# A change to a kernel

A Trainium2 kernel in Tile. Each change is traced through the code before it is run; then its result is given, and at the end why.

## The inputs

From the reference program:

~~~python
D_MODEL = 1024
BATCH = 1
SEQ = 256
DEPTH = 2
N_MIXERS = 2
CONV_WIDTH = 3
ATTN_GROUPS = ((128, 1), (512, 4), (2048, 16))
N_GROUPS = len(ATTN_GROUPS)
HEADS_PER_GROUP = 5
HEAD_DIM = 64
ATTN_WIDTH = N_GROUPS * HEADS_PER_GROUP * HEAD_DIM
ROPE_THETA = 10000.0
D_FF = 2816
N_EXPERTS = 8
TOP_K = 2
D_FF_EXPERT = 2816
RMS_EPS = 1e-6
N_EVEN = (DEPTH + 1) // 2
N_ODD = DEPTH // 2
kernel_name = "hybrid_conv_dilated_attn_moe_adaln"
_drawn_inputs = setup_inputs
def setup_inputs(seed: int = 0) -> dict:
    key = jax.random.key(seed)
    ks = jax.random.split(key, 20)
    D, F, FE, E = D_MODEL, D_FF, D_FF_EXPERT, N_EXPERTS
    def w(k, shape, fan_in, scale=1.0):
        return jax.random.normal(k, shape, jnp.float32) * (scale * fan_in ** -0.5)
    offsets = jax.random.randint(ks[2], (BATCH, 1), 0, 1024, dtype=jnp.int32)
    return {
        "x": jax.random.normal(ks[0], (BATCH, SEQ, D), jnp.float32),
        "c": jax.random.normal(ks[1], (BATCH, D), jnp.float32),
        "positions": offsets + jnp.arange(SEQ, dtype=jnp.int32)[None, :],
        "mod_w": w(ks[3], (DEPTH, 2, D, 3 * D), D, 0.5),
        "mod_b": 0.02 * jax.random.normal(ks[4], (DEPTH, 2, 3 * D), jnp.float32),
        "norm_g": 1.0 + 0.05 * jax.random.normal(ks[5], (DEPTH, 2, D), jnp.float32),
        "conv_w_in": w(ks[6], (N_EVEN, D, 3 * D), D),
        "conv_w": w(ks[7], (N_EVEN, CONV_WIDTH, D), CONV_WIDTH),
        "conv_w_out": w(ks[8], (N_EVEN, D, D), D),
        "ffn_w_gate": w(ks[9], (N_EVEN, D, F), D),
        "ffn_w_up": w(ks[10], (N_EVEN, D, F), D),
        "ffn_w_down": w(ks[11], (N_EVEN, F, D), F),
        "attn_w_qkv": w(ks[12], (N_ODD, D, 3 * ATTN_WIDTH), D),
        "attn_w_o": w(ks[13], (N_ODD, ATTN_WIDTH, D), ATTN_WIDTH),
        "router_w": w(ks[14], (N_ODD, D, E), D),
        "moe_w_gate": w(ks[15], (N_ODD, E, D, FE), D),
        "moe_w_up": w(ks[16], (N_ODD, E, D, FE), D),
        "moe_w_down": w(ks[17], (N_ODD, E, FE, D), FE),
        "final_g": 1.0 + 0.05 * jax.random.normal(ks[18], (D,), jnp.float32),
    }
def setup_inputs(seed=0):
    import zlib
    import numpy as np
    out = dict(_drawn_inputs(seed))
    spreads = {}
    factors = {}
    for name, (base, spread) in spreads.items():
        noise = np.random.default_rng([zlib.crc32(name.encode()), seed]).standard_normal(out[name].shape)
        drawn = base * np.exp(spread * noise) if base else spread * noise
        out[name] = __import__('jax').numpy.asarray(drawn.astype(out[name].dtype))
    for name, factor in factors.items():
        out[name] = (out[name] * factor).astype(out[name].dtype)
    return out
~~~

## The kernel

This version passes the check below. Parts that the changes do not touch are left out, as marked.

~~~python
from collections import deque
from contextlib import ExitStack
import numpy as np
import concourse.bass as bass
import concourse.tile as tile
from concourse import mybir
from concourse._compat import with_exitstack
F32 = mybir.dt.float32
F32R = mybir.dt.float32r
BF16 = mybir.dt.bfloat16
I32 = mybir.dt.int32
AF = mybir.ActivationFunctionType
OP = mybir.AluOpType
AX = mybir.AxisListType
P = 128
D = 1024
S = 256
NT = S // P
KT = D // P
FF = 2816
NE = 8
NH = 15
HPG = 5
HD = 64
AW = NH * HD
EPS = 1e-6
PIECES = [(c, min(512, FF - c)) for c in range(0, FF, 512)]
MAGIC = 12582912.0
NEG = -1.0e30
N_RAW = 5
N_SPLIT = 3
def turn_pieces():
    whole = int("28BE60DB9391054A7F09D5F47D4D377036D8A5664F10E4107F9458EAF7AEF158", 16)
    bits = [(whole >> (256 - 2 - 12 * (j + 1))) & 0xFFF for j in range(4)]
    return [float(np.float32(b * 2.0 ** (-2 - 12 * (j + 1)))) for j, b in enumerate(bits)]
@with_exitstack
def trunk_kernel(ctx: ExitStack, tc: tile.TileContext, a, out):
    nc = tc.nc
    ve, sc, pe, gp = nc.vector, nc.scalar, nc.tensor, nc.gpsimd
    cst = ctx.enter_context(tc.tile_pool(name="cst", bufs=1))
    pers = ctx.enter_context(tc.tile_pool(name="pers", bufs=1))
    ring = ctx.enter_context(tc.tile_pool(name="ring", bufs=2 * N_SPLIT))
    psum = ctx.enter_context(tc.tile_pool(name="psum", bufs=1, space=bass.MemoryType.PSUM))
    ctx.enter_context(tc.manual_schedule())
    def f32(ap):
        return ap.bitcast(F32)
    def mm_tile():
        return psum.tile([P, 1024], F32, name="mm", tag="mm", bufs=3)
    def tp_tile():
        return psum.tile([P, 512], F32, name="tp", tag="tp", bufs=2)
    def mm(o, l, r, start, stop):
        pe.matmul(o, l, r, start=start, stop=stop, skip_group_check=True)
    conv = ExitStack()
    early = conv.enter_context(tc.tile_pool(name="conv", bufs=1))
    cin = cst.tile([P, KT], F32, name="cin")
    nc.sync.dma_start(cin, a["c"].rearrange("b (p k) -> (b p) k", p=P))
    x = pers.tile([P, NT, D], F32, name="x")
    x_in = a["x"].rearrange("b (i p) d -> p (b i) d", p=P)
    cw_rows = cst.tile([24, P], F32, name="cw_rows")
    pos_i = cst.tile([P, NT], I32, name="pos_i")
    inv_f = cst.tile([P, 32], F32, name="inv_f")
    dif = cst.tile([P, P], F32, name="dif")
    gp.iota(dif, pattern=[[1, P]], base=0, channel_multiplier=-1, allow_small_or_imprecise_dtypes=True)
    ones = cst.tile([P, P], F32, name="ones")
    gp.memset(ones, 1.0)
    mhalf = cst.tile([P, P], F32, name="mhalf")
    gp.memset(mhalf, -0.5)
    eps = cst.tile([P, 1], F32, name="eps")
    gp.memset(eps, EPS)
    ident = cst.tile([P, P], F32, name="ident")
    ve.tensor_scalar(ident, dif, 0.0, None, op0=OP.is_equal)
    csil = cst.tile([P, KT], F32, name="csil")
    sc.activation(csil, cin, AF.Silu)
    cb = early.tile([P, KT, 32], F32, name="cb")
    ve.tensor_copy(cb, csil[:, :, None].to_broadcast([P, KT, 32]))
    pick = [early.tile([P, P], F32, name=f"pick{n}") for n in range(3)]
    for n, (first, value) in enumerate(((0, 1.0), (64, 1.0), (64, -0.5))):
        gp.memset(pick[n], 0.0)
        for r in (first, first + 32):
            gp.memset(pick[n][r:r + 1], value)
    warm = cst.tile([P, 1], F32, name="warm")
    sc.activation(warm, eps, AF.Sqrt)
    class Unit:
        def __init__(self, half):
            self.half = half
            self.tiles = []
        def at(self, c0, cw, n=P):
            h, c0 = divmod(c0, self.half)
            assert c0 + cw <= self.half
            return tuple(t[:n, c0:c0 + cw] for t in self.tiles[h])
    class Stream:
        def __init__(self):
            self.items = deque()
            self.ready = deque()
            self.held = deque()
            self.slots = deque((ring, f"raw{n}", False) for n in range(N_RAW))
            self.late = deque()
        def add_slot(self, pool, tag, once=False):
            self.slots.append((pool, tag, once))
        def add_w(self, load, half, parts):
            self.items.append(("w", load, (half, parts)))
        def add_m(self, load, use):
            self.items.append(("m", load, use))
        def add_p(self, load, use):
            self.items.append(("p", load, use))
        def add_stop(self):
            self.items.append(("stop", None, None))
        def go(self):
            assert self.items[0][0] == "stop"
            self.items.popleft()
        def step(self, lo=True):
            kind, load, more = self.items.popleft()
            pool, tag, once = self.slots.popleft()
            if not once:
                self.slots.append((pool, tag, once))
            while any(callable(u) and u.tag == tag for u in self.ready):
                self.use_next()
            raw = pool.tile([P, 2048], F32, name="raw", tag=tag, bufs=1)
            load(raw)
            if kind == "m":
                more(raw)
                return
            if kind == "p":
                def use():
                    more(raw)
                use.tag = tag
                self.ready.append(use)
                return
            half, parts = more
            u = Unit(half)
            self.ready.append(u)
            for n, c0, c1 in parts:
                hi = ring.tile([P, 1024], F32R, name="whi", tag="whi")
                lo_ = ring.tile([P, 1024], F32R, name="wlo", tag="wlo")
                u.tiles.append((hi, lo_))
                sc.activation(hi[:n, :c1 - c0], raw[:n, c0:c1], AF.Copy)
                self.late.append((raw[:n, c0:c1], hi[:n, :c1 - c0], lo_[:n, :c1 - c0]))
            if lo:
                self.finish()
        def finish(self):
            while self.late:
                raw, hi, lo = self.late.popleft()
                ve.tensor_sub(lo, raw, f32(hi))
        def use_next(self):
            for n, u in enumerate(self.ready):
                if callable(u):
                    del self.ready[n]
                    u()
                    return
        def room(self):
            if not self.items or self.items[0][0] == "stop":
                return False
            kind, _, more = self.items[0]
            n = len(more[1]) if kind == "w" else 0 if kind == "p" else 2
            return n + sum(len(u.tiles) for q in (self.ready, self.held) for u in q if not callable(u)) <= 2 * N_SPLIT
        def topup(self, most=99):
            n = len(self.ready)
            while self.room() and len(self.ready) - n < most:
                self.step()
        def get(self, most=99):
            while True:
                while not self.ready:
                    self.step()
                u = self.ready.popleft()
                if not callable(u):
                    break
                u()
            self.held.append(u)
            self.topup(most)
            return u
        def done(self, most=99):
            self.held.popleft()
            self.topup(most)
    st = Stream()
    def add_unit(w, k0, nk, c0, cw):
        def load(raw):
            nc.sync.dma_start(raw[:, :nk * cw].rearrange("p (k n) -> p k n", k=nk),
                              w[k0 * P:(k0 + nk) * P, c0:c0 + cw].rearrange("(k p) n -> p k n", p=P))
        n = nk * cw
        half = n // 2 if n > 1024 else n
        st.add_w(load, half, [(P, c, c + half) for c in range(0, n, half)])
    class Mod:
        def __init__(self, n):
            self.l, self.j = divmod(n, 2)
            self.w = a["mod_w"][self.l, self.j].rearrange("(p k) n -> p k n", p=P)
            self.b = a["mod_b"][self.l, self.j]
        def start_pe(self, pool, cols):
            self.acc = pool.tile([P, 512], F32, name="macc", bufs=2)
            gp.memset(self.acc, 0.0)
            for n, c0 in enumerate(cols):
                nc.sync.dma_start(self.acc[64 * n:64 * n + 1], self.b[c0:c0 + 512].rearrange("(o n) -> o n", o=1))
        def add_pe(self, cols, q):
            def load(raw):
                for n, c0 in enumerate(cols):
                    nc.sync.dma_start(raw.rearrange("p (k s n) -> p k s n", k=2, s=2)[:, :, n, :],
                                      self.w[:, 2 * q:2 * q + 2, c0:c0 + 512])
            def use(raw):
                if q == 0:
                    self.sums = tp_tile() if (self.l, self.j) == (0, 0) else mm_tile()[:, :512]
                r = raw.rearrange("p (k s n) -> p k s n", k=2, s=2)
                for kk in range(2):
                    for n in range(2):
                        g = 32 * (2 * n + kk)
                        mm(self.sums[g:g + 32], cb[:, 2 * q + kk], r[:, kk, n], q == 0, q == 3)
                if q == 3:
                    ve.tensor_add(self.acc, self.acc, self.sums)
                    self.summed = True
            st.add_p(load, use)
        def start_ab(self):
            self.acc_ab = pers.tile([P, 2, 2, 512], F32, name="acc_ab")
            gp.memset(self.acc_ab, 0.0)
            for n in range(2):
                gp.dma_start(self.acc_ab[0:1, :, n], self.b[n * D:(n + 1) * D].rearrange("(o h n) -> o h n", o=1, h=2))
        def start_rows(self, dma=gp):
            self.A = pers.tile([P, D], F32, name="rowA")
            dma.dma_start(self.A[0:1], a["norm_g"][self.l, self.j].rearrange("(o n) -> o n", o=1))
            self.gb = pers.tile([P, D], F32, name="gb")
            gp.partition_broadcast(self.gb, self.A[0:1], channels=P)
            self.B = pers.tile([P, D], F32, name="rowB")
        def start_g(self):
            self.acc_g = pers.tile([P, D], F32, name="acc_g")
            gp.memset(self.acc_g, 0.0)
            gp.dma_start(self.acc_g[0:1], self.b[2 * D:3 * D].rearrange("(o n) -> o n", o=1))
        def add_ab(self, h, q):
            def load(raw):
                for s in range(2):
                    c0 = s * D + h * 512
                    nc.sync.dma_start(raw.rearrange("p (k s n) -> p k s n", k=2, s=2)[:, :, s, :],
                                      self.w[:, 2 * q:2 * q + 2, c0:c0 + 512])
            def use(raw):
                r = raw.rearrange("p (k s n) -> p k s n", k=2, s=2)
                for kk in range(2):
                    acc = self.acc_ab[:, h]
                    ve.scalar_tensor_tensor(acc, r[:, kk], csil[:, 2 * q + kk:2 * q + kk + 1], acc,
                                            op0=OP.mult, op1=OP.add)
            st.add_m(load, use)
        def add_g(self, q):
            def load(raw):
                nc.sync.dma_start(raw.rearrange("p (k n) -> p k n", k=2),
                                  self.w[:, 2 * q:2 * q + 2, 2 * D:3 * D])
            def use(raw):
                r = raw.rearrange("p (k n) -> p k n", k=2)
                for kk in range(2):
                    ve.scalar_tensor_tensor(self.acc_g, r[:, kk], csil[:, 2 * q + kk:2 * q + kk + 1], self.acc_g,
                                            op0=OP.mult, op1=OP.add)
            st.add_m(load, use)
        summed = False
        def rows_ab(self, h):
            c = slice(h * 512, h * 512 + 512)
            p1, p0 = tp_tile(), tp_tile()
            if self.summed:
                mm(p1, pick[2], self.acc, True, True)
                mm(p0, pick[0], self.acc, True, True)
            else:
                mm(p1, mhalf, self.acc_ab[:, h, 1], True, True)
                mm(p0, ones, self.acc_ab[:, h, 0], True, True)
            sc.activation(self.B[:, c], p0, AF.Copy)
            ve.scalar_tensor_tensor(self.A[:, c], p1, -0.5, self.gb[:, c], op0=OP.add, op1=OP.mult)
        def rows_g(self, hs=(0, 1)):
            if hs[0] == 0:
                self.G = pers.tile([P, D], F32, name="rowG")
            for h in hs:
                c = slice(h * 512, h * 512 + 512)
                p0 = tp_tile()
                mm(p0, ones, self.acc_g[:, c], True, True)
                sc.activation(self.G[:, c], p0, AF.Copy)
    mods = [Mod(s) for s in range(4)]
    def plan(units, extra):
        n, m, k = len(units), len(extra), 0
        for i, u in enumerate(units):
            u()
            while k < m and k * n < (i + 1) * m:
                extra[k]()
                k += 1
    def unit(*args):
        return lambda: add_unit(*args)
    def mod_ab(n, hs):
        return [lambda h=h, q=q: mods[n].add_ab(h, q) for h in hs for q in range(4)]
    def mod_g(n):
        return [lambda q=q: mods[n].add_g(q) for q in range(4)]
    w_in, w_out = a["conv_w_in"][0], a["conv_w_out"][0]
    COLS = (D, 2 * D, 0)
    def mod_pe(n, *cols):
        return [lambda q=q: mods[n].add_pe(cols, q) for q in range(4)]
    def in_order(*units):
        for u in units:
            u()
    def in_unit(n, kh, col):
        return unit(w_in, 4 * kh, 4, COLS[n] + 512 * col, 512)
    in_order(*mod_pe(0, 0, D))
    ps = mod_pe(0, 512, D + 512)
    in_order(in_unit(0, 0, 0), ps[0], in_unit(1, 0, 0), *ps[1:], in_unit(2, 0, 0))
    st.add_stop()
    ws = [in_unit(n, 1, 0) for n in range(3)] + [in_unit(n, kh, 1) for n in range(3) for kh in range(2)]
    ms = mod_g(0) + mod_ab(1, (0,))
    for w in ws:
        in_order(w, *ms[:1])
        ms = ms[1:]
    for q in range(4):
        add_unit(w_out, 2 * q, 2, 0, D)
    in_order(*mod_pe(1, 512, D + 512))
    def swiglu_units(wg, wu):
        us = []
        for c0, cw in PIECES:
            for w in (wg, wu):
                nk = 2048 // cw
                us += [unit(w, k0, nk, c0, cw) for k0 in range(0, KT, nk)]
        return us
    def ffn_order(us):
        return [us[0], us[2], us[1], us[3]] + us[4:]
    def down_units(wd):
        return [unit(wd, 2 * q, 2, 0, D) for q in range(FF // 256)]
    units = ffn_order(swiglu_units(a["ffn_w_gate"][0], a["ffn_w_up"][0]))
    plan(units[:3], [])
    plan(units[3:15], mod_g(1) + mod_ab(2, (0, 1)))
    plan(units[15:16], [])
    units = units[16:] + down_units(a["ffn_w_down"][0])
    plan(units[:-4], mod_g(2) + mod_ab(3, (0,)))
    plan(units[-4:], [])
    w_qkv, w_o = a["attn_w_qkv"][0], a["attn_w_o"][0]
    QKV = [(AW, 512), (AW + 512, 448), (0, 512), (512, 448), (2 * AW, 512), (2 * AW + 512, 448)]
    units = [unit(w_qkv, 4 * kh, 4, c0, cw) for c0, cw in QKV for kh in range(2)]
    plan(units[:2], [])
    plan(units[2:], mod_ab(3, (1,)) + mod_g(3))
    for q in range(3):
        add_unit(w_o, 2 * q, 2, 0, D)
    def load_last(raw):
        nc.sync.dma_start(raw[:, :D], w_o[6 * P:7 * P, :])
        nc.sync.dma_start(raw[:HD, D:], w_o[7 * P:AW, :])
    st.add_w(load_last, D, [(P, 0, D), (HD, D, 2 * D)])
    for e in range(NE):
        units = swiglu_units(a["moe_w_gate"][0, e], a["moe_w_up"][0, e])
        if e < NE - 1:
            units += down_units(a["moe_w_down"][0, e])
        else:
            units += [unit(a["moe_w_down"][0, e], k, min(4, FF // P - k), h * 512, 512)
                      for h in range(2) for k in range(0, FF // P, 4)]
        for u in units:
            u()
    ss = {}
    def square_sum(i, h):
        if h == 0:
            ss[i] = pers.tile([P, 2], F32, name="ss", bufs=4)
        scr = pers.tile([P, 512], F32, name="scr", tag="rtmp", bufs=3)
        sc.activation(scr, x[:, i, h * 512:h * 512 + 512], AF.Square, accum_out=ss[i][:, h:h + 1])
    def rstd_of(i):
        v = pers.tile([P, 1], F32, name="var", bufs=2)
        ve.tensor_scalar(v, ss[i][:, 0:1], ss[i][:, 1:2], 1.0 / D, op0=OP.add, op1=OP.mult)
        r = pers.tile([P, 1], F32, name="rms", bufs=2)
        sc.activation(r, v, AF.Sqrt, bias=eps)
        ve.tensor_scalar(v, v, EPS, None, op0=OP.add)
        ve.reciprocal(r, r)
        t = pers.tile([P, 1], F32, name="nwt", bufs=2)
        ve.scalar_tensor_tensor(t, r, v, r, op0=OP.mult, op1=OP.mult)
        y = pers.tile([P, 1], F32, name="rstd", bufs=4)
        ve.scalar_tensor_tensor(y, t, -3.0, r, op0=OP.add, op1=OP.mult)
        return y
    def modulated(i, rstd, mod, hs, h=None):
        if h is None:
            h = pers.tile([P, D], F32, name="h", tag="h", bufs=2)
        c = slice(hs[0] * 512, hs[-1] * 512 + 512)
        ve.scalar_tensor_tensor(h[:, c], x[:, i, c], rstd, mod.A[:, c], op0=OP.mult, op1=OP.mult)
        ve.tensor_add(h[:, c], h[:, c], mod.B[:, c])
        return h
    def split_to(hi, lo, src):
        sc.activation(hi, src, AF.Copy)
        ve.tensor_sub(lo, src, f32(hi))
    def transposed(h, i, q, hT):
        p = tp_tile().rearrange("p (k t) -> p k t", k=4)
        for k in range(4):
            pe.transpose(p[:, k], h[:, (4 * q + k) * P:(4 * q + k + 1) * P], ident)
        split_to(hT[0][:, 4 * q:4 * q + 4, i * P:(i + 1) * P], hT[1][:, 4 * q:4 * q + 4, i * P:(i + 1) * P], p)
    def new_hT():
        return (pers.tile([P, KT, S], F32R, name="hTh"), pers.tile([P, KT, S], F32R, name="hTl"))
    def residual(i, po, mod):
        for h in range(2):
            c = slice(h * 512, h * 512 + 512)
            tmp = pers.tile([P, 512], F32, name="rtmp", tag="rtmp", bufs=3)
            ve.tensor_mul(tmp, po[:, c], mod.G[:, c])
            ve.tensor_add(x[:, i, c], x[:, i, c], tmp)
            square_sum(i, h)
    def wide(po, u, xT, k0, nk, cw, first, last):
        for kk in range(nk):
            k = k0 + kk
            for f in range(cw // P):
                o = po[:, f * S:(f + 1) * S]
                hi, lo = u.at(kk * cw + f * P, P)
                mm(o, hi, xT[0][:, k], first and kk == 0 and f % 2 == 0, False)
                mm(o, hi, xT[1][:, k], False, False)
                mm(o, lo, xT[0][:, k], False, last and kk == nk - 1)
    def rows(po, u, xs, first, last):
        n = len(xs)
        for kk, (xh, xl) in enumerate(xs):
            r = xh.shape[0]
            for c0 in (0, 512):
                wh, wl = u.at(kk * D + c0, 512, r)
                o = po[:, c0:c0 + 512]
                mm(o, xh, wh, first and kk == 0, False)
                mm(o, xh, wl, False, False)
                mm(o, xl, wh, False, last and kk == n - 1)
    def out_proj(n_units, act, after, ahead, mid):
        po = [mm_tile() for _ in range(NT)]
        tail = min(N_SPLIT, n_units)
        for q in range(n_units - tail):
            u = st.get()
            for i in range(NT):
                rows(po[i], u, act(q, i), q == 0, False)
            st.done()
        us = [st.get() for _ in range(tail)]
        for i in range(NT):
            for n, u in enumerate(us):
                q = n_units - tail + n
                rows(po[i], u, act(q, i), q == 0, q == n_units - 1)
                if i == NT - 1:
                    st.done(ahead[n] if n < len(ahead) else 0)
                    if n == tail - 2:
                        mid()
            after(i, po[i])
    def transition(mod_prev, mod, hs=(0, 1), rs=None):
        nxt = {}
        def after(i, po):
            residual(i, po, mod_prev)
            r = rstd_of(i)
            if rs is not None:
                rs[i] = r
            nxt[i] = modulated(i, r, mod, hs)
        return nxt, after
    cosw = cst.tile([P, NT, 64], F32, name="cosw")
    sinw = cst.tile([P, NT, 32], F32, name="sinw")
    order = (0, 2, 1)
    masks = [cst.tile([P, 3, (i + 1) * P], BF16, name=f"mk{i}") for i in range(NT)]
    def make_angles():
        def whole(o, i_):
            ve.tensor_scalar(o, i_, MAGIC, None, op0=OP.add)
            ve.tensor_scalar(o, o, -MAGIC, None, op0=OP.add)
        n = NT * 32
        tmp = pers.tile([P, 7, n], F32, name="angle_p", tag="rtmp", bufs=3)
        rnd = pers.tile([P, 7, n], F32, name="angle_r", tag="rtmp", bufs=3)
        ang, t1, t2 = (rnd[:, k] for k in range(3))
        two = pers.tile([P, 2, n], F32, name="angle_h", tag="rtmp", bufs=3)
        hi, lo = two[:, 0], two[:, 1]
        posf = cst.tile([P, NT], F32, name="posf")
        ve.tensor_copy(posf, pos_i)
        for i in range(NT):
            ve.tensor_scalar(ang[:, i * 32:(i + 1) * 32], inv_f, posf[:, i:i + 1], None, op0=OP.mult)
        ve.tensor_scalar(t1, ang, 4097.0, None, op0=OP.mult)
        ve.tensor_sub(t2, t1, ang)
        ve.tensor_sub(hi, t1, t2)
        ve.tensor_sub(lo, ang, hi)
        yield
        pieces = turn_pieces()
        for k, (src, piece) in enumerate([(hi, c) for c in pieces] + [(lo, c) for c in pieces[:3]]):
            ve.tensor_scalar(tmp[:, k], src, piece, None, op0=OP.mult)
        whole(rnd, tmp)
        ve.tensor_sub(tmp, tmp, rnd)
        yield
        turn, quarter = hi, lo
        ve.tensor_reduce(turn, tmp.rearrange("p k n -> p n k"), axis=AX.X, op=OP.add)
        whole(t2, turn)
        ve.tensor_sub(turn, turn, t2)
        ve.tensor_scalar(quarter, turn, 0.25, None, op0=OP.add)
        whole(t2, quarter)
        ve.tensor_sub(quarter, quarter, t2)
# ... lines 464 to 469 left out
    def make_masks():
        for i in range(NT):
            n = (i + 1) * P
            tmp = pers.tile([P, 2, n], I32, name="mdif", tag="rtmp", bufs=3)
            di, dm = tmp[:, 0], tmp[:, 1]
            gp.iota(di, pattern=[[-1, n]], base=i * P, channel_multiplier=1)
            tmp = pers.tile([P, 4, n], F32, name="mask", tag="h", bufs=2)
            ge, mk = tmp[:, 0], tmp[:, 1:4]
            ve.tensor_scalar(ge, di, 0.0, None, op0=OP.is_ge)
            ve.scalar_tensor_tensor(mk[:, 0], di, float(P), ge, op0=OP.is_le, op1=OP.mult)
            yield
            for g, m in ((2, 3), (1, 15)):
                ve.tensor_scalar(dm, di, m, None, op0=OP.bitwise_and)
                ve.scalar_tensor_tensor(mk[:, g], dm, 0.0, ge, op0=OP.is_equal, op1=OP.mult)
            ve.tensor_scalar(masks[i], mk, -1.0, -NEG, op0=OP.add, op1=OP.mult)
            yield
    rw = cst.tile([P, KT, NE], F32, name="rw")
    tri = cst.tile([P, NE, NE], F32, name="tri")
    upper = cst.tile([P, P], BF16, name="upper")
    ones_b = cst.tile([P, P], BF16, name="ones_b")
    slot = cst.tile([P, P], F32, name="slot")
    def make_routing():
        nc.sync.dma_start(rw, a["router_w"][0].rearrange("(k p) e -> p k e", p=P))
        gp.iota(tri, pattern=[[1, NE], [-1, NE]], base=0, channel_multiplier=0, allow_small_or_imprecise_dtypes=True)
        ve.tensor_scalar(tri, tri, 0.0, None, op0=OP.is_gt)
        ve.tensor_scalar(upper, dif, 0.0, None, op0=OP.is_gt)
        ve.memset(ones_b, 1.0)
        gp.iota(slot, pattern=[[1, P]], base=1, channel_multiplier=0, allow_small_or_imprecise_dtypes=True)
    pool = early
    m0 = mods[0]
    st.step()
    for i in range(NT):
        nc.sync.dma_start(x[:, i], x_in[:, i])
    m0.start_pe(pool, (0, D))
    m0.start_rows(nc.sync)
    st.step()
    for i in range(NT):
        for h in range(2):
            square_sum(i, h)
    rs = [rstd_of(i) for i in range(NT)]
    st.step()
    st.step()
    while st.ready:
        st.use_next()
    m0.rows_ab(0)
    m0.start_pe(pool, (512, D + 512))
    hT = new_hT()
    st.step(lo=False)
    h0 = [modulated(i, rs[i], m0, (0,)) for i in range(NT)]
    st.finish()
    st.step(lo=False)
    for i in range(NT):
        transposed(h0[i], i, 0, hT)
    st.finish()
    nc.sync.dma_start(cw_rows, a["conv_w"][0].rearrange("w (j p) -> (w j) p", p=P))
    nc.sync.dma_start(pos_i, a["positions"].rearrange("b (i p) -> p (b i)", p=P))
    nc.sync.dma_start(inv_f, a["inv_freq"])
    zT = (pool.tile([P, KT, S], F32R, name="zh"), pool.tile([P, KT, S], F32R, name="zl"))
    def conv_uc(pc, cp, up):
        cs = pool.tile([P, 4, S], F32, name="cs", tag="cz")
        sc.activation(cs, cp.rearrange("p (f t) -> p f t", f=4), AF.Copy)
        v = pool.tile([P, 4, S + 2], F32, name="v")
        gp.memset(v[:, :, 0:2], 0.0)
        ve.tensor_mul(v[:, :, 2:], up.rearrange("p (f t) -> p f t", f=4), cs)
        taps = [pool.tile([P, 4, S], F32, name=f"tap{w}") for w in range(3)]
# ... lines 535 to 541 left out
    def conv_b(pc, bp, t):
        z = pool.tile([P, 4, S], F32, name="z", tag="cz")
        for f in (0, 2):
            fs = slice(f, f + 2)
            ve.tensor_mul(z[:, fs], bp.rearrange("p (f t) -> p f t", f=4)[:, fs], t[:, fs])
            ks = slice(pc * 4 + f, pc * 4 + f + 2)
            split_to(zT[0][:, ks], zT[1][:, ks], z[:, fs])
    ps = [mm_tile() for _ in range(3)]
    for n in range(3):
        u = st.get()
        if n == 2:
            m0.rows_ab(1)
            m0.start_g()
        wide(ps[n], u, hT, 0, 4, 512, True, False)
        if n == 2:
            for i in range(NT):
                modulated(i, rs[i], m0, (1,), h0[i])
        st.done()
    st.go()
    st.step(lo=False)
    for i in range(NT):
        transposed(h0[i], i, 1, hT)
    st.finish()
    cwp = tp_tile()
    pe.transpose(cwp[:, :24], cw_rows, ident[:24, :24])
    cwt = cst.tile([P, 24], F32, name="cwt")
    ve.tensor_copy(cwt, cwp[:, :24])
    mods[1].start_ab()
    mods[1].start_rows()
    for n in range(3):
        u = st.get()
        wide(ps[n], u, hT, 4, 4, 512, False, True)
        if n == 1:
            t = conv_uc(0, ps[0], ps[1])
# ... lines 576 to 579 left out
    for n in range(3):
        for kh in range(2):
            u = st.get()
            wide(ps[n], u, hT, 4 * kh, 4, 512, kh == 0, kh == 1)
            if kh == 1 and n == 1:
                t = conv_uc(1, ps[0], ps[1])
            if kh == 1 and n == 2:
                conv_b(1, ps[2], t)
            st.done()
    m0.rows_g()
    mods[1].start_g()
    mods[1].rows_ab(0)
    mods[1].start_pe(pool, (512, D + 512))
    rs = {}
    nxt, after = transition(m0, mods[1], (0,), rs)
    hT = new_hT()
    out_proj(4, lambda q, i: [(zT[0][:, 2 * q + k, i * P:(i + 1) * P], zT[1][:, 2 * q + k, i * P:(i + 1) * P])
                              for k in range(2)], after, (1,), lambda: transposed(nxt[0], 0, 0, hT))
    while any(callable(u) for u in st.ready):
        st.use_next()
    mods[1].rows_ab(1)
    conv.close()
    transposed(nxt[1], 1, 0, hT)
    st.topup()
    with tc.tile_pool(name="ffn", bufs=1) as pool:
        acts = (pool.tile([P, FF // P, S], F32R, name="ah"), pool.tile([P, FF // P, S], F32R, name="al"))
        hooks = {9: lambda: mods[1].rows_g((0,)), 10: lambda: (mods[1].rows_g((1,)), mods[2].start_g()),
                 17: lambda: mods[2].rows_ab(0), 18: lambda: (mods[2].rows_ab(1), mods[3].start_ab()),
                 0: make_routing}
        side = deque([make_masks(), make_angles()])
        idx = 0
        for n, (c0, cw) in enumerate(PIECES):
            nk = 2048 // cw
            pair = [mm_tile() for _ in range(2)]
            turns = [(w, k0) for w in range(2) for k0 in range(0, KT, nk)]
            for w, k0 in ffn_order(turns) if n == 0 else turns:
                u = st.get()
                if idx == 1:
                    for i in range(NT):
                        modulated(i, rs[i], mods[1], (1,), nxt[i])
                    mods[2].start_ab()
                    mods[2].start_rows()
                if idx == 2:
                    for i in range(NT):
                        transposed(nxt[i], i, 1, hT)
                wide(pair[w], u, hT, k0, nk, cw, k0 == 0, k0 + nk == KT)
                st.done()
                if idx in hooks:
                    hooks[idx]()
                elif side and idx > 3 and next(side[0], side) is side:
                    side.popleft()
                idx += 1
            w = cw // P * S
            sg = pers.tile([P, 1024], F32, name="sgh", tag="h", bufs=2)
            sc.activation(sg[:, :w], pair[0][:, :w], AF.Silu)
            ve.tensor_mul(sg[:, :w], sg[:, :w], pair[1][:, :w])
            fs = slice(c0 // P, (c0 + cw) // P)
            split_to(acts[0][:, fs], acts[1][:, fs], sg[:, :w].rearrange("p (f t) -> p f t", t=S))
        def first_half():
            for q in range(2):
                transposed(nxt[0], 0, q, hT)
        nxt, after = transition(mods[1], mods[2])
        hT = new_hT()
        out_proj(FF // 256, lambda q, i: [(acts[0][:, k, i * P:(i + 1) * P], acts[1][:, k, i * P:(i + 1) * P])
                                          for k in (2 * q, 2 * q + 1)], after, (1, 1), first_half)
    attn = ExitStack()
    pool = attn.enter_context(tc.tile_pool(name="attn", bufs=1))
    if True:
        kT = pool.tile([P, 8, S], F32, name="kT")
        qT = pool.tile([P, 8, S], F32, name="qT")
        vv = pool.tile([P, NT, AW], F32, name="vv")
        oT = None
        pend = deque()
        def rope_post(po, i, cw, dst, b0):
            nh = cw // HD
            src = po[:, i * 512:i * 512 + cw].rearrange("p (h d) -> p h d", d=HD)
            r = pool.tile([P, 512], F32, name="rope", bufs=3)
            r2 = pool.tile([P, 512], F32, name="rope2")
# ... lines 658 to 665 left out
            def later():
                p = tp_tile()
                nb = (cw + P - 1) // P
                for b in range(nb):
                    w = min(P, cw - b * P)
                    pe.transpose(p[:w, b * P:(b + 1) * P], r[:, b * P:b * P + w], ident)
                full = cw // P
                sc.activation(dst[:, b0:b0 + full, i * P:(i + 1) * P],
                              p[:, :full * P].rearrange("p (b t) -> p b t", t=P), AF.Copy)
                if full < nb:
                    sc.activation(dst[:HD, b0 + full, i * P:(i + 1) * P], p[:HD, full * P:(full + 1) * P], AF.Copy)
            pend.append(later)
        for n, (c0, cw) in enumerate(QKV):
            if n == 2:
                mods[2].rows_g()
                mods[3].start_g()
                mods[3].start_rows()
            po = mm_tile()
            def part(i, kh, u):
                for kk in range(4):
                    k = 4 * kh + kk
                    ts = slice(i * P, (i + 1) * P)
                    wh, wl = u.at(kk * cw, cw)
                    o = po[:, i * 512:i * 512 + cw]
                    mm(o, hT[0][:, k, ts], wh, k == 0, False)
                    mm(o, hT[0][:, k, ts], wl, False, False)
                    mm(o, hT[1][:, k, ts], wh, False, k == KT - 1)
            def post(i):
                while pend:
                    pend.popleft()()
                if n < 4:
                    rope_post(po, i, cw, kT if n < 2 else qT, 4 * (n % 2))
                else:
                    sc.activation(vv[:, i, (n - 4) * 512:(n - 4) * 512 + cw], po[:, i * 512:i * 512 + cw], AF.Copy)
            if n == 0:
                us = [st.get() for _ in range(2)]
                for kh in range(2):
                    part(0, kh, us[kh])
                for q in range(2):
                    transposed(nxt[1], 1, q, hT)
                st.topup()
                post(0)
                for kh in range(2):
                    part(1, kh, us[kh])
                    st.done()
                post(1)
            else:
                for kh in range(2):
                    u = st.get()
# ... lines 715 to 720 left out
        its = [(j, i) for j in range(HPG) for i in range(NT)]
        Ss, Ps, PTs = {}, {}, {}
        scale = HD ** -0.5
        def head(j, g):
            hd = order[g] * HPG + j
            return hd, slice(HD * (hd % 2), HD * (hd % 2) + HD)
        def scores(it):
            j, i = it
            n = (i + 1) * P
            pv = mm_tile()[:, :768].rearrange("p (g s) -> p g s", g=3)
            for g in range(3):
                hd, rs_ = head(j, g)
                mm(pv[:, g, :n], qT[rs_, hd // 2, i * P:(i + 1) * P], kT[rs_, hd // 2, :n], True, True)
            s = pool.tile([P, 3, S], F32, name="s", bufs=3)
            mx = pool.tile([P, 1], F32, name="mx", bufs=3)
            den = pool.tile([P, 1], F32, name="den", bufs=3)
# ... lines 737 to 740 left out
        def expo(it):
            n = (it[1] + 1) * P
            s, mx, den = Ss[it]
            sc.activation(s[:, :, :n], s[:, :, :n], AF.Exp, bias=mx, scale=scale, accum_out=den)
        def norm(it):
            n = (it[1] + 1) * P
            s, mx, den = Ss[it]
            ve.reciprocal(den, den)
            ve.tensor_scalar(s[:, :, :n], s[:, :, :n], den, None, op0=OP.mult)
        def probs(it):
            s = Ss.pop(it)[0]
            n = it[1] + 1
            p = mm_tile()[:, :768].rearrange("p (g t) -> p g t", g=6)
            for g in range(3):
                for b in range(n):
                    pe.transpose(p[:, g * n + b], s[:, g, b * P:(b + 1) * P], ident)
            Ps[it] = p
        def probs_out(it):
            n = it[1] + 1
            pt = pers.tile([P, 6, P], F32, name="pt", tag="h", bufs=2)
            sc.activation(pt[:, :3 * n], Ps.pop(it)[:, :3 * n], AF.Copy)
            PTs[it] = pt
# ... lines 763 to 777 left out
        N = len(its)
# ... lines 779 to 790 left out
        def attn_act(q, i):
            r = []
            for k in (2 * q, 2 * q + 1):
                m = P if k < 7 else HD
                r.append((oT[0][:m, k, i * P:(i + 1) * P], oT[1][:m, k, i * P:(i + 1) * P]))
            return r
        attn.close()
        moe = ctx.enter_context(tc.tile_pool(name="moe", bufs=1))
        mods[3].rows_ab(0)
        mods[3].rows_ab(1)
        nxt, after = transition(mods[2], mods[3])
# ... lines 802 to 804 left out
        hT32 = moe.tile([P, KT, S], F32, name="hT32", tag="xgl")
    lg = moe.tile([P, NT, NE], F32, name="lg")
    sel = moe.tile([P, NT, NE], BF16, name="sel")
    gates = moe.tile([P, NT, NE], F32, name="gates")
    px = moe.tile([P, NT, NE], F32, name="px")
    def router(i):
        lp = tp_tile()
        for k in range(KT):
            mm(lp[:, :NE], hT32[:, k, i * P:(i + 1) * P], rw[:, k], k == 0, k == KT - 1)
        return lp
    def for_router(i):
        for q in range(2):
            p = tp_tile().rearrange("p (k t) -> p k t", k=4)
            for k in range(4):
                pe.transpose(p[:, k], nxt[i][:, (4 * q + k) * P:(4 * q + k + 1) * P], ident)
            sc.activation(hT32[:, 4 * q:4 * q + 4, i * P:(i + 1) * P], p, AF.Copy)
    def choose(i, lp):
        ve.tensor_copy(lg[:, i], lp[:, :NE])
        l = lg[:, i]
        gt = moe.tile([P, NE, NE], F32, name="rgt", bufs=2)
        eq = moe.tile([P, NE, NE], F32, name="req", bufs=2)
        other = l[:, None, :].to_broadcast([P, NE, NE])
        own = l[:, :, None].to_broadcast([P, NE, NE])
        ve.tensor_tensor(eq, other, own, op=OP.is_equal)
        ve.tensor_tensor(gt, other, own, op=OP.is_gt)
        ve.tensor_mul(eq, eq, tri)
        ve.tensor_add(gt, gt, eq)
        rank = moe.tile([P, NE], F32, name="rank", bufs=2)
        ve.tensor_reduce(rank, gt, axis=AX.X, op=OP.add)
# ... lines 834 to 839 left out
    def weigh(i):
        mx = moe.tile([P, 1], F32, name="rmx", bufs=2)
        ve.tensor_reduce(mx, lg[:, i], axis=AX.X, op=OP.max, negate=True)
        ex = moe.tile([P, NE], F32, name="rex", bufs=2)
        sc.activation(ex, lg[:, i], AF.Exp, bias=mx)
        den = moe.tile([P, 1], F32, name="rden", bufs=2)
        ve.scalar_tensor_tensor(gates[:, i], ex, 1.0, sel[:, i], op0=OP.mult, op1=OP.mult, accum_out=den)
        ve.reciprocal(den, den)
        ve.tensor_scalar(gates[:, i], gates[:, i], den, None, op0=OP.mult)
    xg, Gs, GTs = {}, {}, {}
    def one_hot(pr):
        G = pers.tile([P, NT, 2, P], F32R, name="G", tag="gb")
        for i in range(NT):
            for b in range(2):
                e = 2 * pr + b
                ve.tensor_scalar(G[:, i, b], slot, px[:, i, e:e + 1], None, op0=OP.is_equal)
        Gs[pr] = G
    def gather(pr, part):
        if part == 0:
            xg[pr] = (moe.tile([P, KT, S], F32R, name="xgh"), moe.tile([P, KT, S], F32R, name="xgl", tag="xgl"))
        which, q = divmod(part, 2)
        src = (hh, hl)[which]
        G = Gs[pr]
# ... lines 863 to 873 left out
    def gather_t(pr):
        G = Gs[pr]
        GT = moe.tile([P, 2, S], F32R, name="GT", bufs=2)
        p = tp_tile()
        for b in range(2):
            for i in range(NT):
                pe.transpose(p[:, b * S + i * P:b * S + (i + 1) * P], f32(G[:, i, b]), ident)
        sc.activation(GT.rearrange("p b t -> p (b t)"), p, AF.Copy)
        GTs[pr] = GT
    def finish_expert(e, po, hs=(0, 1), tiles=[]):
        if hs[0] == 0:
            tiles[:] = (pers.tile([P, D], F32R, name="oh", tag="acc_g"),
                        pers.tile([P, D], F32R, name="ol", tag="rowA"),
                        pers.tile([P, D], F32, name="og", tag="h", bufs=2))
# ... lines 888 to 895 left out
        def back(i, h):
            l = GTs[e // 2][:, e % 2, i * P:(i + 1) * P]
            p = tp_tile()
            c = slice(h * 512, h * 512 + 512)
            mm(p, l, oh[:, c], True, False)
            mm(p, l, ol[:, c], False, True)
            ve.scalar_tensor_tensor(x[:, i, c], p, gates[:, i, e:e + 1], x[:, i, c], op0=OP.mult, op1=OP.add)
        return [lambda i=i, h=h: back(i, h) for h in hs for i in range(NT)]
    def overflow():
        wg, wu, wd = a["moe_w_gate"][0], a["moe_w_up"][0], a["moe_w_down"][0]
        gov = moe.tile([P, NT, NE], F32, name="gov")
        po, pg = mm_tile(), mm_tile()
        for i in range(NT):
            ve.scalar_tensor_tensor(gov[:, i], px[:, i], P + 0.5, gates[:, i], op0=OP.is_gt, op1=OP.mult)
        for i in range(NT):
            hs = pers.tile([P, D], F32, name="ovs", tag="acc_g")
            ve.tensor_add(hs, f32(hh[:, i]), f32(hl[:, i]))
            hTo = pers.tile([P, KT, P], F32, name="ovt", tag="rowA")
# ... lines 914 to 918 left out
            for e in range(NE):
                for f0 in range(0, FF, 256):
                    for n, w in enumerate((wg, wu)):
                        for k in range(0, KT, 2):
                            wt = pers.tile([P, 2, 256], F32, name="ovw", tag="rtmp", bufs=3)
# ... lines 924 to 926 left out
                    sg = moe.tile([P, 256], F32, name="ova")
# ... lines 928 to 932 left out
                    sT = moe.tile([P, 2, P], F32, name="ovb")
                    sc.activation(sT.rearrange("p f t -> p (f t)"), p[:, :256], AF.Copy)
                    for f in range(2):
                        r0 = f0 + f * P
                        for h in range(2):
                            wt = pers.tile([P, 512], F32, name="ovd", tag="rtmp", bufs=3)
                            nc.sync.dma_start(wt, wd[e, r0:r0 + P, h * 512:h * 512 + 512])
                            mm(po[:, h * 512:h * 512 + 512], sT[:, f], wt, r0 == 0, r0 + P == FF)
                for h in range(2):
                    c = slice(h * 512, h * 512 + 512)
                    og = pers.tile([P, 512], F32, name="ovo", tag="rtmp", bufs=3)
# ... lines 944 to 946 left out
    hh = pers.tile([P, NT, D], F32R, name="hh", tag="hTh")
    hl = pers.tile([P, NT, D], F32R, name="hl", tag="hTl")
# ... lines 949 to 970 left out
    most = moe.tile([P, 1], F32, name="most")
    ve.tensor_reduce(most, cnt[:, :NE], axis=AX.X, op=OP.max)
    over = moe.tile([P, 1], I32, name="over")
    ve.tensor_scalar(over, most, P + 0.5, None, op0=OP.is_gt)
    fg = pers.tile([P, D], F32, name="fg", tag="rowB")
# ... lines 976 to 980 left out
    def soon(n, fn):
        due.append((used + n, fn))
    def used_one():
        nonlocal used
        st.done()
        used += 1
        for _ in range(len(due)):
            when, fn = due.popleft()
            if when <= used:
                fn()
            else:
                due.append((when, fn))
    for e in range(NE):
# ... lines 994 to 997 left out
        for n, (c0, cw) in enumerate(PIECES):
# ... lines 999 to 1016 left out
            act = pers.tile([P, 512], F32, name="act", tag="h", bufs=2)
            sc.activation(act[:, :cw], po[:, :cw], AF.Silu)
            ve.tensor_mul(act[:, :cw], act[:, :cw], po[:, 512:512 + cw])
            def later(act=act, c0=c0, cw=cw, aT=aT):
                p = tp_tile()
                nf = cw // P
                for f in range(nf):
                    pe.transpose(p[:, f * P:(f + 1) * P], act[:, f * P:(f + 1) * P], ident)
                if not aT:
                    aT.extend(moe.tile([P, FF // P, P], F32R, name=n) for n in ("ah", "al"))
                fs = slice(c0 // P, c0 // P + nf)
                split_to(aT[0][:, fs].rearrange("p f t -> p (f t)"), aT[1][:, fs].rearrange("p f t -> p (f t)"),
                         p[:, :cw])
# ... lines 1030 to 1032 left out
        def act_e(k):
            return aT[0][:, k], aT[1][:, k]
        if e == NE - 1:
            break
        po = mm_tile()
# ... lines 1038 to 1048 left out
    for h in range(2):
        c = slice(h * 512, h * 512 + 512)
        po = mm_tile()
# ... lines 1052 to 1062 left out
        if h == 0:
            sc.activation(warm, eps, AF.Sqrt)
            for i in range(NT):
                def end(i=i, fn=fns[i]):
                    fn()
                    square_sum(i, 0)
                    xf = moe.tile([P, 512], F32, name=f"xf{i}", tag="xgl" if i else "xgh")
                    ve.tensor_mul(xf, x[:, i, :512], fg[:, :512])
                    xs[i] = xf
                soon(2 + i, end)
            xs = {}
        else:
# ... lines 1075 to 1078 left out
            for i in range(NT):
                r = rstd_of(i)
                o = pers.tile([P, 512], F32, name="o", tag="rtmp", bufs=3)
# ... lines 1082 to 1086 left out
_INS = ["x", "c", "positions", "mod_w", "mod_b", "norm_g", "conv_w_in", "conv_w", "conv_w_out", "ffn_w_gate",
        "ffn_w_up", "ffn_w_down", "attn_w_qkv", "attn_w_o", "router_w", "moe_w_gate", "moe_w_up", "moe_w_down",
        "final_g"]
def build(arrays):
    import concourse.bacc as bacc
    nc = bacc.Bacc("TRN2", target_bir_lowering=False, num_devices=1)
    args = {}
    for name, arr in arrays.items():
        args[name] = nc.dram_tensor(f"in_{name}_dram", arr.shape, mybir.dt.from_np(arr.dtype),
                                    kind="ExternalInput").ap()
    out = nc.dram_tensor("out_0_dram", (1, S, D), F32, kind="ExternalOutput").ap()
    with tile.TileContext(nc) as tc:
        trunk_kernel(tc, args, out)
    return nc
def kernel(**inputs):
    from concourse.bass_utils import run_bass_kernel_spmd
    arrays = {name: np.ascontiguousarray(inputs[name]) for name in _INS}
    freq = np.float32(10000.0) ** (-np.arange(0, HD, 2, dtype=np.float32) / np.float32(HD))
    arrays["inv_freq"] = np.ascontiguousarray(np.broadcast_to(freq.astype(np.float32), (P, HD // 2)))
    nc = build(arrays)
    r = run_bass_kernel_spmd(nc, [{f"in_{n}_dram": v for n, v in arrays.items()}], core_ids=[0])
    return r.results[0]["out_0_dram"]
~~~

## The check

Each version is built for the chip and then run in the instruction-level simulator with its race detector on. The run must end, and the outputs must be finite and agree with the reference within bounds. A version can fail by a data race, a semaphore race, a deadlock, NaN or inf, wrong values, a read of memory that it has not written, or a refusal by the build. The simulator fills memory that was never written with NaN and refuses most reads of bytes that still belong to an earlier tile. Tile gives a tile its slot at its first write; tiles of one tag take their slots in the order in which the code first writes them, while other ready work may be reordered; a deadlock over slots is found when the kernel is built.

## Change 1, to the kernel above

~~~diff
--- before.py
+++ after.py
@@ -186,6 +186,7 @@
             self.b = a["mod_b"][self.l, self.j]
         def start_pe(self, pool, cols):
             self.acc = pool.tile([P, 512], F32, name="macc", bufs=2)
+            self.summed = False
             gp.memset(self.acc, 0.0)
             for n, c0 in enumerate(cols):
                 nc.sync.dma_start(self.acc[64 * n:64 * n + 1], self.b[c0:c0 + 512].rearrange("(o n) -> o n", o=1))
@@ -256,13 +257,17 @@
                 mm(p0, ones, self.acc_ab[:, h, 0], True, True)
             sc.activation(self.B[:, c], p0, AF.Copy)
             ve.scalar_tensor_tensor(self.A[:, c], p1, -0.5, self.gb[:, c], op0=OP.add, op1=OP.mult)
+            self.summed = False
         def rows_g(self, hs=(0, 1)):
             if hs[0] == 0:
                 self.G = pers.tile([P, D], F32, name="rowG")
             for h in hs:
                 c = slice(h * 512, h * 512 + 512)
                 p0 = tp_tile()
-                mm(p0, ones, self.acc_g[:, c], True, True)
+                if self.summed:
+                    mm(p0, pick[h], self.acc, True, True)
+                else:
+                    mm(p0, ones, self.acc_g[:, c], True, True)
                 sc.activation(self.G[:, c], p0, AF.Copy)
     mods = [Mod(s) for s in range(4)]
     def plan(units, extra):
@@ -292,13 +297,14 @@
     in_order(in_unit(0, 0, 0), ps[0], in_unit(1, 0, 0), *ps[1:], in_unit(2, 0, 0))
     st.add_stop()
     ws = [in_unit(n, 1, 0) for n in range(3)] + [in_unit(n, kh, 1) for n in range(3) for kh in range(2)]
-    ms = mod_g(0) + mod_ab(1, (0,))
+    more = mod_ab(1, (0,)) + mod_pe(0, 2 * D, 2 * D + 512)
     for w in ws:
-        in_order(w, *ms[:1])
-        ms = ms[1:]
+        in_order(w, *more[:1])
+        more = more[1:]
     for q in range(4):
         add_unit(w_out, 2 * q, 2, 0, D)
-    in_order(*mod_pe(1, 512, D + 512))
+        if q == 1:
+            in_order(*mod_pe(1, 512, D + 512))
     def swiglu_units(wg, wu):
         us = []
         for c0, cw in PIECES:
@@ -372,13 +378,12 @@
         split_to(hT[0][:, 4 * q:4 * q + 4, i * P:(i + 1) * P], hT[1][:, 4 * q:4 * q + 4, i * P:(i + 1) * P], p)
     def new_hT():
         return (pers.tile([P, KT, S], F32R, name="hTh"), pers.tile([P, KT, S], F32R, name="hTl"))
-    def residual(i, po, mod):
-        for h in range(2):
-            c = slice(h * 512, h * 512 + 512)
-            tmp = pers.tile([P, 512], F32, name="rtmp", tag="rtmp", bufs=3)
-            ve.tensor_mul(tmp, po[:, c], mod.G[:, c])
-            ve.tensor_add(x[:, i, c], x[:, i, c], tmp)
-            square_sum(i, h)
+    def residual(i, h, po, mod):
+        c = slice(h * 512, h * 512 + 512)
+        tmp = pers.tile([P, 512], F32, name="rtmp", tag="rtmp", bufs=3)
+        ve.tensor_mul(tmp, po[:, c], mod.G[:, c])
+        ve.tensor_add(x[:, i, c], x[:, i, c], tmp)
+        square_sum(i, h)
     def wide(po, u, xT, k0, nk, cw, first, last):
         for kk in range(nk):
             k = k0 + kk
@@ -388,38 +393,45 @@
                 mm(o, hi, xT[0][:, k], first and kk == 0 and f % 2 == 0, False)
                 mm(o, hi, xT[1][:, k], False, False)
                 mm(o, lo, xT[0][:, k], False, last and kk == nk - 1)
-    def rows(po, u, xs, first, last):
+    def rows(po, u, xs, first, last, cols=(0, 512)):
         n = len(xs)
         for kk, (xh, xl) in enumerate(xs):
             r = xh.shape[0]
-            for c0 in (0, 512):
+            for c0 in cols:
                 wh, wl = u.at(kk * D + c0, 512, r)
                 o = po[:, c0:c0 + 512]
                 mm(o, xh, wh, first and kk == 0, False)
                 mm(o, xh, wl, False, False)
                 mm(o, xl, wh, False, last and kk == n - 1)
-    def out_proj(n_units, act, after, ahead, mid):
+    def out_proj(n_units, act, after, ahead, mid, tail=N_SPLIT, start=None):
         po = [mm_tile() for _ in range(NT)]
-        tail = min(N_SPLIT, n_units)
         for q in range(n_units - tail):
             u = st.get()
             for i in range(NT):
                 rows(po[i], u, act(q, i), q == 0, False)
             st.done()
+        if start is not None:
+            start()
         us = [st.get() for _ in range(tail)]
-        for i in range(NT):
-            for n, u in enumerate(us):
-                q = n_units - tail + n
-                rows(po[i], u, act(q, i), q == 0, q == n_units - 1)
-                if i == NT - 1:
+        qs = range(n_units - tail, n_units)
+        for u, q in zip(us, qs):
+            rows(po[0], u, act(q, 0), q == 0, q == n_units - 1)
+        for h in range(2):
+            after(0, h, po[0])
+        for h in range(2):
+            for n, (u, q) in enumerate(zip(us, qs)):
+                if h == 1 and n == tail - 1:
+                    mid()
+                rows(po[1], u, act(q, 1), q == 0, q == n_units - 1, (512 * h,))
+                if h == 1:
                     st.done(ahead[n] if n < len(ahead) else 0)
-                    if n == tail - 2:
-                        mid()
-            after(i, po[i])
+            after(1, h, po[1])
     def transition(mod_prev, mod, hs=(0, 1), rs=None):
         nxt = {}
-        def after(i, po):
-            residual(i, po, mod_prev)
+        def after(i, h, po):
+            residual(i, h, po, mod_prev)
+            if h == 0:
+                return
             r = rstd_of(i)
             if rs is not None:
                 rs[i] = r
@@ -551,7 +563,7 @@
         u = st.get()
         if n == 2:
             m0.rows_ab(1)
-            m0.start_g()
+            m0.start_pe(pool, (2 * D, 2 * D + 512))
         wide(ps[n], u, hT, 0, 4, 512, True, False)
         if n == 2:
             for i in range(NT):
@@ -586,17 +598,16 @@
             if kh == 1 and n == 2:
                 conv_b(1, ps[2], t)
             st.done()
-    m0.rows_g()
-    mods[1].start_g()
-    mods[1].rows_ab(0)
-    mods[1].start_pe(pool, (512, D + 512))
     rs = {}
     nxt, after = transition(m0, mods[1], (0,), rs)
     hT = new_hT()
+    def start():
+        m0.rows_g()
+        mods[1].rows_ab(0)
+        mods[1].start_pe(pool, (512, D + 512))
+        mods[1].start_g()
     out_proj(4, lambda q, i: [(zT[0][:, 2 * q + k, i * P:(i + 1) * P], zT[1][:, 2 * q + k, i * P:(i + 1) * P])
-                              for k in range(2)], after, (1,), lambda: transposed(nxt[0], 0, 0, hT))
-    while any(callable(u) for u in st.ready):
-        st.use_next()
+                              for k in range(2)], after, (1,), lambda: transposed(nxt[0], 0, 0, hT), 2, start)
     mods[1].rows_ab(1)
     conv.close()
     transposed(nxt[1], 1, 0, hT)
~~~

### Trace

1. The hunks in order.
 - `start_pe` adds `self.summed = False`.
 - `rows_ab` ends with `self.summed = False`. `rows_g` gains a branch on `self.summed` using `pick[h]` and `self.acc` (tag "macc", bufs 2; PSUM tag "tp", bufs 2).
 - The stream list drops `mod_g(0)`, puts `mod_ab(1,(0,))` first, then `mod_pe(0, 2*D, 2*D+512)`; the four `mod_pe(1,...)` items move between w_out units 1 and 2.
 - `residual` takes one half `h`; `rows` takes `cols`.
 - `out_proj` gets `tail` and `start`, splits row tile 1 by column half, and moves `mid`.
 - `after` takes `(i, h, po)`.
 - `m0.start_g()` becomes `m0.start_pe`.
 - The work before the conv `out_proj` moves into `start()`, and the draining `while` loop is removed.

2. The items numbered from 0, with raw slot = n mod 5 (`N_RAW = 5`): 0-3 first pe group; 4 in0; 5 ps0; 6 in1; 7-9 ps1-3; 10 in2; then 11 w0, 12 ab0, 13 w1, 14 ab1, 15 w2, 16 ab2, 17 w3, 18 ab3, 19 w4, 20 P0, 21 w5, 22 P1, 23 w6, 24 P2, 25 w7, 26 P3, 27 w8, 28 o0, 29 o1, 30-33 M0-M3, 34 o2, 35 o3, 36 first ffn unit. `room` allows 6 tiles, two per weight unit; a "p" item costs 0, an "m" item 2.

3. Is `mods[1].acc_ab` in place before ab0 is stepped? After `st.go()` one `st.step(lo=False)` takes only w0. `mods[1].start_ab()` is printed before the next `get`. That `get` holds w0 and tops up with 12, 13, 14, 15. The old list had `g0` in that place, so ab0 is earlier than before, yet still after `start_ab`. Closed by the position of `mods[1].start_ab()`.

4. Is `m0.acc` the right tile for P3, and do P uses happen in order? `m0.start_pe(pool, (2*D, 2*D + 512))` runs at n == 2 of the first loop, after `m0.rows_ab(1)`. By then the get of in2 has popped ps1-3, so `summed` was True for `rows_ab(1)`. The new tile is the third "macc"; it takes the slot of the first, last read by the `rows_ab(0)` matmuls.
 Running on: (0,0) gets w3 and its `done` steps 23, 24. (0,1) gets w4; `done` steps 25 in slot 0, where P0 waits, so `use_next` runs P0 first and takes a tp tile for `sums`. (1,0): 27 in slot 2 forces P1. (1,1): 28. (2,0): the get pops P2 then w7; `done` steps 29, 30, then 31 in slot 1, forcing P3, then 32 and 33. P3 performs `ve.tensor_add(self.acc, self.acc, self.sums)` and sets `summed`. (2,1): w8, then 34.
 P0 to P3 run in order, all after `start_pe`. `sums` holds one tp slot meanwhile; no printed line asks for another tp tile between them (conv_uc is partly left out).

5. `rows_g` by number. Bias sits on acc rows 0 (column 2D) and 64 (2D+512). `g = 32 * (2 * n + kk)` puts n = 0 on partitions 0 and 32, n = 1 on 64 and 96. Each quadrant of `sums` holds 32 equal rows from `cb`. `pick[0]` is 1.0 on rows 0 and 32; `pick[1]` is 1.0 on rows 64 and 96. So `mm(p0, pick[h], self.acc, True, True)` gives the sum over both k-parities plus bias, broadcast to 128 rows, with h matching the column half. `pick` and acc are SBUF fp32 tiles, p0 is one PSUM bank. Slices 2D..3D stay inside `mod_w`'s 3D columns. Each quadrant's start at q == 0 clears only its own quadrant of the bank, which is the zero region the Trainium skill's PSUM page gives. The values hold.

6. Can M0-M3 run before `mods[1].start_pe`, which would lack `acc` or lose `summed`? In `out_proj` two mm tiles are `po`. q = 0: get o0, rows, `done` steps 35 in slot 0: M0 forced, and `self.sums = mm_tile()[:, :512]` takes the third mm. q = 1: get o1, `done` steps 36 in slot 1: M1 forced; room is then full. M2 and M3 remain in `ready`. `start()` runs `mods[1].start_pe`. Then the get of o2 pops M2 and M3; M3 adds into `acc` and sets `summed`. M0 and M1 read neither `acc` nor `summed`. The question closes on the tile count of 6 after item 36.

7. PSUM "mm" slots: conv's `ps` were three. First writes are po[0], po[1] in rows of q = 0, then M0's. The three old tiles are read by `conv_uc(1, ...)` and `conv_b(1, ps[2], t)`, both emitted before. M0 therefore waits on vector work already queued, with nothing in that work waiting on M0. `sums` is released by M3's add, before the next `mm_tile` in the ffn loop. No cycle.

8. `start()` order: `m0.rows_g()` sees m0 `summed` True. `mods[1].rows_ab(0)` sees the class value False and uses `acc_ab[:, 0]`, complete since ab3 (item 18). `mods[1].start_pe` takes the second "macc" slot, last read in m0's `rows_ab(1)`. `mods[1].start_g` comes before any `mod_g(1)` step, since those items follow unit 39 and only 36 has been stepped. Both readers of `after` are ready: `m0.G`, and `mods[1].A`/`B` first halves.

9. The removed drain: which waits or uses went with it? M3 is already run by the get of o2, so `mods[1].rows_ab(1)` takes the `pick` branch with a finished `acc`. No callable remains at `conv.close()`; every later item is "w" or "m". After `rows_ab(1)`, `summed` is False, so the later `mods[1].rows_g((0,))` reads `acc_g`, not the freed `acc`. The added reset is what makes that right.

10. `out_proj` new loops, tail 2: row tile 0 over o2, o3, all columns; `after(0, 0)`, `after(0, 1)`, the second building `nxt[0]`. Then tile 1: h = 0 columns 0 over both units; `after(1, 0)`; h = 1: o2, `done(1)`, then `mid()`, o3, `done(0)`, `after(1, 1)`. Unit o2's tiles are last read by its h = 1 rows, before its `done`, so item 37's `whi`/`wlo` wait only on earlier PE work. `mid` reads `nxt[0]`, set by then. Each column half is its own bank (512 fp32), so vector reading half 0 while PE writes half 1 does not share a bank. The start flag is false throughout the tail since q ≥ 2.
 With 11 ffn units tail is 3: q = 8, 9, 10, last flag at 10, two `done(1)` calls and a `done(0)`. `square_sum(i, 0)` still allocates `ss[i]` first, and `rstd_of` runs only at h = 1.

11. The attention `out_proj` call is left out (lines 944-946). It fits the default tail if it passes `after` straight; `attn_act`'s 64-row piece goes through `u.at(kk*D + c0, 512, r)` with c0 = 0 or 512, in bounds. Pools gain no tile: `macc` keeps bufs 2 and `m0.acc_g` is gone, so space does not grow.

12. Weighing: no fault was found on the printed lines. The riskiest new access is M3's use of `mods[1].acc`, ordered after `start_pe` by the room limit that keeps M2 and M3 in `ready` until the get of o2. The next is stale `summed` in `rows_g`, closed by the reset in `rows_ab`. The remaining doubt is the unseen attention call. The forecast is a pass.

Verdict before the run: it passes the check (chance of passing: 88 in 100).

### Result

The version passed the check.

## Why change 1 passed

A near version deadlocked:

~~~text
DeadlockException: Deadlock detected!
Tile acc_g_2158 (needed by I-2159, InstMemset from kernel.py::223) is waiting for a slot of tag 'acc_g' (without tag= or offset=, a tile's tag is its name) of pool 'pers' (bufs=1); all of that tag's slots are held by acc_g_1244.
Tile raw_1872 (needed by I-1873, InstDMACopy from kernel.py::177) is waiting for a slot of tag 'raw1' of pool 'ring' (bufs=1); all of that tag's slots are held by raw_1732.
If the tiles on a line above must be live at the same time, raise bufs= for their tag or give some of them another tag.
  line 1116, in kernel: nc = build(arrays)
  line 1108, in build: with tile.TileContext(nc) as tc:
~~~

From that version to this one:

~~~diff
--- before.py
+++ after.py
@@ -250,5 +250,5 @@
             c = slice(h * 512, h * 512 + 512)
             p1, p0 = tp_tile(), tp_tile()
-            if self.summed and h is not None:
+            if self.summed:
                 mm(p1, pick[2], self.acc, True, True)
                 mm(p0, pick[0], self.acc, True, True)
@@ -258,4 +258,5 @@
             sc.activation(self.B[:, c], p0, AF.Copy)
             ve.scalar_tensor_tensor(self.A[:, c], p1, -0.5, self.gb[:, c], op0=OP.add, op1=OP.mult)
+            self.summed = False
         def rows_g(self, hs=(0, 1)):
             if hs[0] == 0:
~~~

The fragile place is the flag that `rows_g` now reads. `mods[1]` gets `summed = True` when M3 adds into `acc`, and `acc` is a "macc" tile of the conv pool, which `conv.close()` gives up right after `mods[1].rows_ab(1)`. Later, ffn hooks 9 and 10 call `mods[1].rows_g`, which must read `acc_g`, filled by `mod_g(1)`. The line `self.summed = False` at the end of `rows_ab` makes it do so.

The near version lacks that line; its `h is not None` is always true and changes nothing. There `rows_g` takes `mm(p0, pick[h], self.acc, True, True)` and keeps conv tiles in use deep into the ffn loop.

The message names `acc_g_2158` waiting on `acc_g_1244` and `raw_1872` waiting on `raw_1732`, but not `acc`. Likely the ffn tiles `ah`/`al`, first written after the first piece, need conv's bytes; those writes wait for the matmuls of hooks 9 and 10, which stand behind `wide` matmuls whose operands come from the stalled ScalarE and VectorE queues. The raw slots and the old `acc_g` then never come free.

The deciding rule is the code's: the flag must fall before any reader that comes after the tile it selects dies. In the kernel before the change, `rows_g` read only `acc_g`.

The trace in hindsight. The forecast was right. Step 9 decided it: after `rows_ab(1)` the flag is False, so `rows_g` "reads `acc_g`, not the freed `acc`", and the near version, which differs in effect only by that reset, deadlocked. Recounting items 0 to 36, their slots modulo 5 and the limit of 6 tiles agrees with steps 2 to 6, and M2 and M3 do stay in `ready` until the get of o2. Step 4 rested partly on the left-out part of `conv_uc`, and step 11 on the left-out attention call; the passing run settles both doubts for this build and simulator, and nothing about the chip.

To carry over. When a change lets a second consumer choose its source by a flag, follow the flag from each setter to each later reader, and check that it is cleared before any reader that comes after the pool of the tile it selects is closed.
